# A change to a kernel

A Trainium2 kernel in raw Bass. Each change is traced through the code before it is run; then its result is given, and at the end why.

## The inputs

From the reference program:

~~~python
D_MODEL = 1024
BATCH = 1
SEQ = 256
DEPTH = 2
HEAD_DIM = 64
HEADS_PER_GROUP = 4
GROUP_WIDTH = HEADS_PER_GROUP * HEAD_DIM
N_MIXERS = 4
D_MIX = N_MIXERS * GROUP_WIDTH
MLA_Q_RANK = 192
MLA_KV_RANK = 128
MLA_NOPE_DIM = HEAD_DIM
MLA_ROPE_DIM = 32
MLA_V_DIM = HEAD_DIM
ROPE_THETA = 10000.0
Q_BLOCK = 128
MOBA_BLOCK = 256
MOBA_TOPK = 3
MOBA_Q_CHUNK = 32
CONV_WIDTH = 31
NUM_BUCKETS = 32
MAX_DISTANCE = 1024
NORM_EPS = 1e-6
COLS_MLA = MLA_Q_RANK + MLA_KV_RANK + MLA_ROPE_DIM
COLS_SB = 3 * GROUP_WIDTH
COLS_MOBA = 3 * GROUP_WIDTH
COLS_CONV = 2 * GROUP_WIDTH
COLS_GATE = D_MIX
D_IN_PROJ = COLS_MLA + COLS_SB + COLS_MOBA + COLS_CONV + COLS_GATE
SPLITS = [COLS_MLA, COLS_MLA + COLS_SB, COLS_MLA + COLS_SB + COLS_MOBA,
          COLS_MLA + COLS_SB + COLS_MOBA + COLS_CONV]
CHUNK = 64
N_MIXERS_2 = 2
GLA_HEADS = 4
GLA_DK = D_MODEL // 2
GLA_DV = D_MODEL
GLA_DK_HEAD = GLA_DK // GLA_HEADS
GLA_DV_HEAD = GLA_DV // GLA_HEADS
GLA_GATE_RANK = 16
MAX_REL = 128
def setup_inputs(seed=0):
    out = dict(first_inputs(seed))
    for name, value in second_inputs(seed + 1).items():
        if name != "x":
            out[name + "_2"] = value
    return out
def setup_inputs(seed=0):
    import zlib
    import numpy as np
    out = dict(_drawn_inputs(seed))
    spreads = {}
    factors = {'mla_q_norm_g': 5.222,
     'mla_kv_norm_g': 2.984,
     'conv_ln_b': 3.386,
     'gla_b_gk_2': 7.111,
     'gla_g_norm_2': 23.59,
     'att_b_in_2': 7.52,
     'att_rel_bias_2': 5.903}
    for name, (base, spread) in spreads.items():
        noise = np.random.default_rng([zlib.crc32(name.encode()), seed]).standard_normal(out[name].shape)
        drawn = base * np.exp(spread * noise) if base else spread * noise
        out[name] = __import__('jax').numpy.asarray(drawn.astype(out[name].dtype))
    for name, factor in factors.items():
        out[name] = (out[name] * factor).astype(out[name].dtype)
    return out
~~~

## The kernel

This version passes the check below. Parts that the changes do not touch are left out, as marked.

~~~python
from contextlib import ExitStack
import math
import concourse.bass as bass
from concourse import mybir
import numpy as np
F32 = mybir.dt.float32
U32 = mybir.dt.uint32
I32 = mybir.dt.int32
ALU = mybir.AluOpType
ACT = mybir.ActivationFunctionType
P = 128
S = 256
NT = S // P
D = 1024
KC = D // P
DEPTH = 2
EPS = 1e-6
ROOT_GUESS = 0x5F3759DF
H = 4
HD = 64
QR, KVR, RD = 192, 128, 32
# ... lines 22 to 25 left out
GW = H * HD
TAPS = 31
# ... lines 28 to 34 stand in the diff
T1 = U1 // SLOTS
ORDER = "wwawawwawwawawwa" "wawawawa" "wwawwa"
W_AT = [n for n, c in enumerate(ORDER) if c == "w"]
A_AT = [n for n, c in enumerate(ORDER) if c == "a"]
# ... lines 39 to 49 left out
CHUNK = 64
GLA = 512
GLA_SCALE = float(GLA // H) ** -0.5
ALPHA = (2.0 * DEPTH) ** 0.25
LN_EPS = 1e-5
ATT_H = 16
# ... lines 56 to 62 stand in the diff
N_FF0 = N_GLA + NG
N_ATT = N_FF0 + 2 * GROUPS + 15
N_FF1 = N_ATT + 16
# ... lines 66 to 74 stand in the diff
    def at(self, layer, k):
        return layer * self.per + k if self.per else k
class Chain:
    def __init__(self, eng, sem):
        self.eng, self.sem, self.base, self.n = eng, sem, 0, 0
    def enter(self, turn, per):
        self.start, self.per = self.base + self.n, per
        self.base, self.n = self.start + turn * per, 0
    def leave(self, turns):
        assert self.n == self.per, ("steps in the loop", self.n)
        self.base, self.n = self.start + turns * self.per, 0
    def do(self, ins):
        ins.then_inc(self.sem, 1)
        self.n += 1
    def pass_waits(self):
        self.eng.sem_inc(self.sem, 1)
        self.n += 1
    def sync(self, back=0):
        self.eng.wait_ge(self.sem, self.base + self.n - back)
def build(nc, x, units, cols, small, post_g, consts, onehot, rel_bias, ccol, colb_in, ada_rows,
          ln_rows, low_in, gk_in, att_line, v_row, out):
    with ExitStack() as ctx:
        def sb(name, shape, dt=F32):
            return ctx.enter_context(nc.sbuf_tensor(name, shape, dt))
        def sem(name):
            return ctx.enter_context(nc.semaphore(name))
        def event(name, per):
            return Event(sem(name), per)
        bank = [ctx.enter_context(nc.psum_tensor(f"bank{i}", [P, 512], F32)) for i in range(8)]
        G, A = bank[:4], bank[4:]
        OB = (G[0:2], A[1:3])
# ... lines 106 to 110 left out
        raw = sb("raw", [P, SLOTS, UNIT])
        xt = sb("xt", [P, NT, D])
        xs = sb("xs", [P, NT, D])
        hT = sb("hT", [P, KC, S])
        gateT = sb("gateT", [P, KC, S])
        yT = sb("yT", [P, KC, S])
        ada = sb("ada", [P, 6 * D])
# ... lines 118 to 131 left out
        cact = sb("cact", [P, KC])
# ... lines 133 to 145 left out
        bst = sb("bst", [P, NT, 12])
        bag = sb("bag", [P, NT, 2])
        colb = sb("colb", [P, NCOLB])
        wlow = sb("wlow", [P, KC, 16])
        wgk = sb("wgk", [17, GLA])
        arena = sb("arena", [P, ARENA])
# ... lines 152 to 162 left out
            return view
        view1 = views()
# ... lines 165 to 171 stand in the diff
        cT = view1(3, S)
        qn = view1(NT, H, QD)
        kn = view1(NT, H, QD)
        va = view1(NT, H, HD)
        qT = view1(H, S)
# ... lines 177 to 180 left out
        vBC = view1(NT, 2 * GW)
        spl = view1(1536)
        lbeta = view1(1536)
        nl = view1(1536)
# ... lines 185 to 216 stand in the diff
        bcur = view4(4)
        qk4 = view4(2, 2, S)
        v4 = view4(NT, GW)
        rr_dram = nc.dram_tensor("rr_scratch", (H, 384), F32, kind="Internal").ap()
        landed = [sem(f"landed{i}") for i in range(SLOTS)]
        used = [sem(f"used{i}") for i in range(SLOTS)]
# ... lines 223 to 263 left out
        z_conv = event("z_conv", 2)
        sso_ready = event("sso_ready", 1)
# ... lines 266 to 277 stand in the diff
        qkm_ready, vg_ready, gate_ready = sem("qkm_ready"), sem("vg_ready"), sem("gate_ready")
        attp_ready, att_ready, kep_ready, ken_ready = (sem(n) for n in ("attp_ready", "att_ready", "kep_ready", "ken_ready"))
# ... lines 280 to 287 stand in the diff
        qa_ready, ka_ready = event("qa_ready", 2), event("ka_ready", 2)
        v4_ready, oq_ready = event("v4_ready", 2), event("oq_ready", 1)
        def wait_landed(eng, turns, n):
            eng.wait_ge(landed[n % SLOTS], 16 * (turns + n // SLOTS + 1))
        def wait_used(eng, turns, n):
            eng.wait_ge(used[n % SLOTS], turns + n // SLOTS + 1)
# ... lines 294 to 296 left out
        def _(sp):
            sp.dma_start(xt[:], x.rearrange("a (t p) d -> p (a t) d", p=P)).then_inc(x_in, 16)
            sp.dma_start(kst[:], consts).then_inc(const_in, 16)
            sp.dma_start(oneh[:], onehot).then_inc(rel_in, 16)
            sp.dma_start(cact[:], ccol).then_inc(rel_in, 16)
            for s in range(SLOTS):
                sp.dma_start(raw[:, s, :], units[s, :, :]).then_inc(landed[s], 16)
            with sp.Fori(1, N_UNITS // SLOTS) as i:
                for s in range(SLOTS):
                    sp.wait_ge(used[s], i)
                    sp.dma_start(raw[:, s, :], units[i * SLOTS + s, :, :]).then_inc(landed[s], 16)
# ... lines 308 to 311 left out
        def _(pool):
            pool.memset(zeros[:], 0.0).then_inc(zeros_ready, 1)
            pool.memset(relb[:], 1.0).then_inc(ones_ready, 1)
            def layer_vectors(l):
# ... lines 316 to 319 left out
                pool.dma_start(gb[:], post_g[l, :, :].to_broadcast([P, D])).then_inc(layer_in.sem, 16)
# ... lines 321 to 323 left out
            pool.dma_start(colb[:], colb_in).then_inc(colb_ready, 16)
# ... lines 325 to 329 left out
            pool.dma_start(zline[:], bass.AP(rr_dram.tensor, 0, [[1, P], [384, H], [1, S]])).then_inc(line_in, 16)
            pool.wait_ge(line_in, 16)
            pool.tensor_copy(moba_bias[:], zline[:, :, ::-1]).then_inc(bias_ready, 1)
# ... lines 333 to 339 stand in the diff
            def norm_rows(s):
# ... lines 341 to 362 stand in the diff
                head_biases(qd + 1)
            norm_rows(3)
        @block.scalar
        def _(act):
# ... lines 367 to 381 left out
            act.activation(cact[:], cact[:], ACT.Silu).then_inc(cact_ready, 1)
            act.wait_ge(x_in, 16)
            act.wait_ge(const_in, 16)
            with act.Fori(0, DEPTH) as l:
# ... lines 386 to 401 left out
                for t in range(NT):
                    ch.do(act.activation(cn[:, t, 0:QR], mu[:, t, 0:QR], ACT.Square, accum_out=ss[:, t:t + 1]))
                    last = act.activation(cn[:, t, QR:], mu[:, t, QR:QR + KVR], ACT.Square,
# ... lines 405 to 470 left out
                for i, u in enumerate((U_O2, U_O3)):
                    wait_used(act, T1 * l, u)
                    for t in range(NT):
                        last = act.activation(xs[:, t, i * 512:(i + 1) * 512], OB[i][t][:], ACT.Square,
# ... lines 475 to 477 left out
                last.then_inc(sso_ready.sem, 1)
# ... lines 479 to 487 left out
            def relu_group(turns, n, k):
                wait_used(act, turns, n)
                act.activation(relu[:, k], A[0][:], ACT.Relu).then_inc(relu_ready.sem, 1)
# ... lines 491 to 502 stand in the diff
            act.activation(low[0:16, :], A[1][0:16, 0:S], ACT.Copy).then_inc(low_ready, 1)
            act.wait_ge(lgp_ready, 1)
            for t in range(NT):
                ch.do(act.activation(las[:, t, :], A[t][:], ACT.Abs))
# ... lines 507 to 509 left out
            act.activation(las[:], las[:], ACT.Ln, bias=1.0).then_inc(las_ready, 1)
            act.wait_ge(cump_ready, 1)
            for g in range(2):
                act.activation(cum[:, 2 * g:2 * g + 2, :], A[g][:], ACT.Copy).then_inc(cum_ready, 1)
            act.wait_ge(cum_ready, 2)
            act.activation(epos[:], cum[:], ACT.Exp).then_inc(decay_ready, 1)
            act.activation(eneg[:], cum[:], ACT.Exp, scale=-1.0).then_inc(decay_ready, 1)
            for h in range(H):
                for c in range(S // CHUNK):
                    e = (c + 1) * CHUNK
                    act.activation(eend[:, h, e - CHUNK:e], cum[:, h, e - CHUNK:e], ACT.Exp, scale=-1.0,
                                   bias=cum[:, h, e - 1:e]).then_inc(decay_ready, 1)
# ... lines 522 to 525 left out
            def gates(g0):
                for g in (g0, g0 + 1):
                    wait_used(act, 0, N_GLA + GW_AT[8 + g])
# ... lines 529 to 534 left out
            for g in range(2):
                act.activation(state[:, 0, 2 * g:2 * g + 2, :], G[g][:], ACT.Copy).then_inc(st0_ready, 1)
# ... lines 537 to 543 left out
            relu_groups(N_FF0, 9)
# ... lines 545 to 551 stand in the diff
            def four_heads(qd, more=True):
# ... lines 553 to 560 left out
                    keys(qd + 1)
# ... lines 562 to 571 stand in the diff
        @block.vector
        def _(dve):
# ... lines 574 to 588 left out
            def ada_unit(l, a):
                n, c0 = A_AT[a], 2 * (a % 4)
                wait_landed(dve, T1 * l, n)
                dst = ada[:, bass.ds((3 * l + a // 4) * D, D)]
                for i in range(2):
                    w = raw[:, n % SLOTS, i * D:(i + 1) * D]
                    cc = cact[:, c0 + i:c0 + i + 1]
                    if c0 + i == 0:
                        ins = dve.tensor_scalar(dst, w, cc, None, ALU.mult)
                    else:
                        if i == 0:
                            wait_used(dve, T1 * l, A_AT[a - 1])
                        ins = dve.scalar_tensor_tensor(dst, w, cc, dst, ALU.mult, ALU.add)
                    if i == 0:
                        ch.do(ins)
                        ch.sync()
                    else:
                        ins.then_inc(used[n % SLOTS], 1)
            def taps(j0, j1):
                for j in range(j0, j1):
                    for c in range(2):
                        w = col[:, C_DWW + 31 * c + j:C_DWW + 31 * c + j + 1]
                        if j == 0:
                            ins = dve.tensor_scalar(cacc[:, c, :], xg[:, c, 0:S], w,
                                                    col[:, C_DWB + c:C_DWB + c + 1], ALU.mult, ALU.add)
                        else:
                            ch.sync(1 if c == 0 or j0 < j < TAPS - 1 else 0)
                            ins = dve.scalar_tensor_tensor(cacc[:, c, :], xg[:, c, j:j + S], w, cacc[:, c, :],
# ... lines 617 to 805 left out
            def coefficients(lay):
                dve.wait_ge(modc_psum.sem, modc_psum.at(lay, 1))
# ... lines 808 to 810 left out
                dve.wait_ge(modc_used.sem, modc_used.at(lay, 1))
# ... lines 812 to 823 left out
                        ch.do(dve.tensor_tensor(ucoef[:, s, 1, :], tmp[:], sh, ALU.add))
# ... lines 825 to 834 stand in the diff
                    else:
                        ch.do(ins)
            def stage_input(s):
                for q in range(2, 4):
                    dve.wait_ge(tp_ready.sem, tp_ready.at(s, q + 1))
                    for i in range(2):
# ... lines 841 to 884 stand in the diff
                    ch.do(dve.bn_aggr(bag[:, t, :], bst[:, t, :]))
                ch.sync()
                dve.tensor_scalar(ms[:, 0:2], bag[:, :, 1], LN_EPS, None, ALU.add).then_inc(ms_ready.sem, 1)
                inv_root(RE + 2 + s, 2)
                for t in range(NT):
                    dve.tensor_scalar(xs[:, t, :], xt[:, t, :], bag[:, t, 0:1], rs[:, t:t + 1], ALU.subtract,
                                      ALU.mult).then_inc(xn_ready.sem, 1)
            def x_rows(s):
                dve.wait_ge(xn_ready.sem, xn_ready.at(s, 2))
# ... lines 894 to 897 left out
                dve.tensor_tensor(xt[:], xt[:], ln_row[:, 1, :].unsqueeze(1).to_broadcast([P, NT, D]), ALU.add).then_inc(xu_ready.sem, 1)
            def square(s, g, k):
                dve.wait_ge(relu_ready.sem, relu_ready.at(s // 2, g + 1))
                dve.tensor_tensor(hid[:, k], relu[:, k], relu[:, k], ALU.mult).then_inc(hid_ready.sem, 1)
            def hidden_sums(s, g, k):
                a = [[hid[:, k, c, t * P:(t + 1) * P] for c in range(2)] for t in range(NT)]
                dve.wait_ge(hid_ready.sem, hid_ready.at(s // 2, g + 1))
                ch.do(dve.tensor_tensor(hsum[:, k, 0], a[1][0], a[1][1], ALU.add))
                ch.do(dve.tensor_tensor(hsum[:, k, 2], a[0][0], a[1][0], ALU.subtract))
                ch.sync(1)
                ch.do(dve.tensor_tensor(hsum[:, k, 1], hsum[:, k, 0], a[0][0], ALU.subtract))
                ch.sync()
                dve.tensor_tensor(hsum[:, k, 3], a[0][1], hsum[:, k, 1], ALU.subtract).then_inc(hsum_ready.sem, 1)
            def weight_sums(turns, n, k):
                b = [[raw[:, n % SLOTS, c * D + h * 512:c * D + (h + 1) * 512] for h in range(2)] for c in range(2)]
                w = wsum[k]
                wait_landed(dve, turns, n)
                ch.do(dve.tensor_tensor(w[:, 0], b[0][1], b[0][0], ALU.subtract))
                ch.do(dve.tensor_tensor(w[:, 2], b[1][1], b[0][1], ALU.subtract))
                ch.sync(1)
                ch.do(dve.tensor_tensor(w[:, 1], b[1][1], w[:, 0], ALU.subtract))
                ch.sync()
                dve.tensor_tensor(w[:, 3], w[:, 1], b[1][0], ALU.subtract).then_inc(wsum_ready.sem, 1)
            def seven_sums(last):
                p = [b[:] for b in SB]
                c = [[ytmp[:, t, h * 512:(h + 1) * 512] for h in range(2)] for t in range(NT)]
                wait_used(dve, 0, last)
                ch.do(dve.tensor_copy(c[0][0], p[0]))
                ch.sync()
                ch.do(dve.tensor_tensor(c[0][1], c[0][0], p[5], ALU.add))
                ch.do(dve.tensor_tensor(c[0][0], c[0][0], p[1], ALU.add))
                ch.sync(1)
                ch.do(dve.tensor_tensor(c[1][0], c[0][1], p[6], ALU.add))
                ch.do(dve.tensor_tensor(c[0][1], c[0][1], p[4], ALU.add))
                ch.sync(1)
                ch.do(dve.tensor_tensor(c[1][1], c[1][0], p[4], ALU.add))
# ... lines 934 to 936 left out
            def half_residual(s, h):
                lay, g = s // 2, s % 2
# ... lines 939 to 975 stand in the diff
                for g in range(2):
                    b, c = G[2 * i + g][:].rearrange("p (h s) -> p h s", h=2), slice(2 * g, 2 * g + 2)
                    if i == 0:
                        for dst, e in ((qf, epos), (qb, eneg)):
                            dve.scalar_tensor_tensor(dst[:, c, :], b, GLA_SCALE, e[:, c, :], ALU.mult, ALU.mult).then_inc(qkm_ready, 1)
                    else:
# ... lines 982 to 988 stand in the diff
                for i, m in enumerate((lower, upper)):
                    if i:
                        dve.wait_ge(att_ready, 2 * t + 1)
                    dve.copy_predicated(att[:, :, t, :], m.unsqueeze(1).to_broadcast([P, H, P]),
                                        A[2 * t + i][:].rearrange("p (h q) -> p h q", h=H)).then_inc(att_ready, 1)
            for c, (b0, b1) in ((1, G[2:4]), (2, G[0:2])):
# ... lines 995 to 999 left out
                for h in range(H):
                    e = (c + 1) * CHUNK - 1
                    dve.scalar_tensor_tensor(state[:, c, h, :], state[:, c - 1, h, :], epos[:, h, e:e + 1],
# ... lines 1003 to 1009 stand in the diff
            for t in range(NT):
# ... lines 1011 to 1013 left out
            for q in range(4):
                dve.wait_ge(ogp_ready, q + 1)
                for i in range(2):
                    c = 2 * q + i
# ... lines 1018 to 1052 stand in the diff
                h0 = HE + H * qd
                def scores_max(j):
                    head_max(h0, j, (A[1], A[2]), tcur[:, j, :], 1.0, True)
# ... lines 1056 to 1061 left out
                if more:
                    queries(qd + 1)
# ... lines 1064 to 1095 stand in the diff
            def unit_t(turns, n, act_t, b, stage=None):
                s = n % SLOTS
                wait_landed(pe, turns, n)
                for c in range(2):
                    for k in range(KC):
                        if c == 0 and stage is not None:
                            wait_input(stage, k)
                        mm = pe.matmul(b[:, c * S:(c + 1) * S], raw[:, s, k * 256 + c * P:k * 256 + (c + 1) * P],
                                       act_t[:, k, :], start=(k == 0), stop=(k == KC - 1))
                mm.then_inc(used[s], 1)
            def unit_n(turns, n, act_t, banks, half, width=512):
                s = n % SLOTS
                wait_landed(pe, turns, n)
# ... lines 1109 to 1113 left out
                mm.then_inc(used[s], 1)
# ... lines 1115 to 1308 left out
            def seven_products(s, turns, n, g, k, stop=False):
                b = [[raw[:, n % SLOTS, c * D + h * 512:c * D + (h + 1) * 512] for h in range(2)] for c in range(2)]
                a = [[hid[:, k, c, t * P:(t + 1) * P] for c in range(2)] for t in range(NT)]
                w = wsum[k]
                def product(i, x, y):
                    return pe.matmul(SB[i][:], x, y, start=False, stop=stop)
                wait_landed(pe, turns, n)
                pe.wait_ge(hid_ready.sem, hid_ready.at(s // 2, g + 1))
                product(0, a[0][0], b[0][0])
                product(1, a[0][1], b[1][0])
                pe.wait_ge(hsum_ready.sem, hsum_ready.at(s // 2, g + 1))
                product(2, hsum[:, k, 3], b[1][1])
                pe.wait_ge(wsum_ready.sem, wsum_ready.at(s // 2, g + 1))
                product(4, hsum[:, k, 0], w[:, 0])
# ... lines 1323 to 1340 stand in the diff
                unit_t(turns, n, hT, A[0])
            def net(s, n0, per):
                step = per // 3
# ... lines 1344 to 1363 stand in the diff
            pe.wait_ge(gla_in, 32)
            pe.wait_ge(u_dve.sem, 4)
            for k in range(KC):
# ... lines 1367 to 1441 left out
            for w in range(4):
                unit_n(0, N_GLA + GW_AT[12 + w], yT, G[2 * (w % 2):2 * (w % 2) + 2], w // 2)
            stage_input(1, xs)
            pe.wait_ge(zeros_ready, 1)
            net(1, N_FF0, 9)
# ... lines 1447 to 1454 stand in the diff
                                       raw[:, n % SLOTS, k * GW:(k + 1) * GW], start=(k == 0), stop=(k == KC - 1))
                mm.then_inc(used[n % SLOTS], 1)
# ... lines 1457 to 1477 left out
            def four_heads(qd, more=True):
                h0 = HE + H * qd
                pe.wait_ge(qa_ready.sem, qa_ready.at(qd, 2))
# ... lines 1481 to 1487 stand in the diff
                turn(h0, 0, (A[3], A[0]), True)
                turn(h0, 1, (A[3], A[0]), True)
                two_scores(h0, 2)
# ... lines 1491 to 1497 stand in the diff
                turn(h0, 2, (A[3], A[0]), True)
# ... lines 1499 to 1502 left out
                else:
                    pe.wait_ge(oq_ready.sem, H - 1)
                    wait_landed(pe, 0, N_ATT + 14)
# ... lines 1506 to 1509 left out
                    out_part(N_ATT + 13, G[3], 1, 0, 4, start=True).then_inc(used[(N_ATT + 13) % SLOTS], 1)
            wait_input(2, 1)
            unit_t(0, N_ATT, hT, G[0], 2)
# ... lines 1513 to 1519 stand in the diff
                mm = out_part(N_ATT + 14, G[t], t, 6, 8, stop=True)
            mm.then_inc(used[(N_ATT + 14) % SLOTS], 1)
            unit_n(0, N_ATT + 15, yT, G[2:4], 1)
# ... lines 1523 to 1556 left out
def t_unit(w, c0):
    return w[:, c0:c0 + 256].reshape(KC, P, 256).transpose(1, 0, 2).reshape(P, UNIT)
def n_unit(w, c0, half, width=512):
# ... lines 1560 to 1562 left out
def ada_unit(w, a):
    return w[2 * (a % 4) * P:(2 * (a % 4) + 2) * P, (a // 4) * D:(a // 4 + 1) * D].reshape(2, P, D).transpose(1, 0, 2).reshape(P, UNIT)
# ... lines 1565 to 1569 left out
def lay_out(i):
# ... lines 1571 to 1576 left out
    for l in range(DEPTH):
# ... lines 1578 to 1595 left out
        uq = np.zeros((2 * P, H * QD), np.float32)
        uq[:QR] = i["mla_w_uq"][l]
# ... lines 1598 to 1604 stand in the diff
    ws += [t_unit(w, 2 * GLA + D + 256 * c) for c in range(4)]
    ws += [n_unit(wo, 512 * c, half) for half in range(2) for c in range(2)]
    part = [None] * NG
    for n, u in zip(GW_AT + GA_AT, ws + ada1[:AG]):
# ... lines 1609 to 1628 left out
    b_ada, b_in = i["b_ada_2"].reshape(DEPTH, 6, D), i["att_b_in_2"][0].reshape(3, D)
    ln_g, ln_b = i["ln_g_2"].reshape(2 * DEPTH, D), i["ln_b_2"].reshape(2 * DEPTH, D)
    qk = np.stack([b_in[0].reshape(H, 2, P), b_in[1].reshape(H, 2, P)], 1)
    colb = np.concatenate([columns(b_ada[:, [0, 1, 3, 4]].reshape(-1)), columns(ln_g[:3].reshape(-1)),
                           columns(ln_b[:3].reshape(-1)), columns(i["gla_g_norm_2"][0].reshape(-1)),
                           columns(qk.reshape(-1))], 1)
    low = i["gla_w_in_2"][0][:, 2 * GLA + 2 * D:]
    rb = i["att_rel_bias_2"][0]
    line = rb[:, np.clip(np.arange(384) - (P - 1), -P, P) + P]
    return {
# ... lines 1639 to 1645 stand in the diff
    }
# ... lines 1647 to 1655 left out
~~~

## The check

Each version is built for the chip and then run in the instruction-level simulator with its race detector on. The run must end, and the outputs must be finite and agree with the reference within bounds. A version can fail by a data race, a semaphore race, a deadlock, NaN or inf, wrong values, a read of memory that it has not written, or a refusal by the build. The simulator fills memory that was never written with NaN and refuses most reads of bytes that still belong to an earlier tile.

## Change 1, to the kernel above

~~~diff
--- before.py
+++ after.py
@@ -28,7 +28,7 @@
 NB = 32
 NEG = -3.0e38
 UNIT = 2048
-SLOTS = 3
+SLOTS = 5
 W1 = 18
 A1 = 12
 U1 = W1 + A1
@@ -56,7 +56,7 @@
 GROUPS = 16
 B_ADA, B_LNG, B_LNB, B_GN, B_QK = 0, 64, 88, 112, 120
 NCOLB = 136
-ARENA = 25200
+ARENA = 21104
 AG = 9
 NG = 16 + AG
 N_GLA = DEPTH * U1
@@ -66,9 +66,10 @@
 SEVEN = GROUPS - 1
 GW_AT = [w + w // 2 for w in range(16)]
 GA_AT = [3 * a + 2 for a in range(AG - 1)] + [NG - 1]
+ADA_1 = [N_GLA + n for n in GA_AT] + [N_FF0 + 3 + 3 * g for g in range(SEVEN - 1)] + [N_FF0 + 2 + 3 * (SEVEN - 1)]
 RE = 4 * DEPTH
 HE = 8 * DEPTH
-ACT_STEPS, DVE_STEPS, ATT_STEPS = 20, 185, 20
+ACT_STEPS, DVE_STEPS = 20, 185
 class Event:
     def __init__(self, sem, per):
         self.sem, self.per = sem, per
@@ -165,7 +166,6 @@
         col = view1(NCOL)
         sm = view1(NSMALL)
         gb = view1(D)
-        zline = view1(H, S)
         moba_bias = view1(H, S)
         mu = view1(NT, MLA_IN)
         cn = view1(NT, QR + KVR)
@@ -185,32 +185,31 @@
         th = view1(2, S)
         xg = view1(2, TAPS - 1 + S)
         cacc = view1(2, S)
-        cnat = view1(NT, GW)
-        zT = view1(2, S)
+        zline = view1(H, S)
+        cnat = zline[:, 0:2, :]
+        zT = zline[:, 2:4, :]
         view2 = views()
-        gate_row = view2(DEPTH, 2, D)
+        gate_row = view2(3, D)
         ln_row = view2(2, D)
         shsc = view2(4 * KC)
         ucoef = view2(4, 2, KC)
         ytmp = view2(NT, D)
-        stay = 4 * D + 2 * D + 4 * KC + 8 * KC + NT * D
+        stay = 3 * D + 2 * D + 4 * KC + 8 * KC + NT * D
         view3 = views(stay)
         low = view3(S)
-        la = view3(NT, GLA)
-        las = view3(NT, GLA)
-        cum = view3(H, S)
+        state = view3(3, H, S)
+        la, las = (state[:, i].rearrange("p h s -> p (h s)").rearrange("p (t d) -> p t d", t=NT) for i in range(2))
+        cum = state[:, 2]
         epos, eneg, eend = view3(H, S), view3(H, S), view3(H, S)
         qf, qb, kf, kb, ke = (view3(H, S) for _ in range(5))
         ken = view3(NT, H, P)
         vg = yT.rearrange("p k s -> p (k s)").rearrange("p (t d) -> p t d", t=NT)
         att = view3(H, NT, P)
-        state = view3(3, H, S)
         view4 = views(stay)
         hsum = view4(3, 4, P)
         relu = view4(3, 2, S)
         hid = view4(3, 2, S)
-        tbias = view4(ATT_H, S)
-        tline = view4(ATT_H, S)
+        tline = view4(H, S)
         tcur = view4(H, S)
         vrow = view4(D)
         vcur = view4(GW)
@@ -266,12 +265,12 @@
         zeros_ready, low_ones, att_zero = sem("zeros_ready"), sem("low_ones"), sem("att_zero")
         colb_ready, gla_in, row_in, lnrow_in, line2_in = (sem(n) for n in (
             "colb_ready", "gla_in", "row_in", "lnrow_in", "line2_in"))
-        tb_ready = event("tb_ready", 3)
+        tb_ready = sem("tb_ready")
         modc_psum, modr_psum = event("modc_psum", 1), event("modr_psum", 2)
         modc_used, coef_ready, gate_used = event("modc_used", 1), event("coef_ready", 1), event("gate_used", 2)
         tp_ready = event("tp_ready", 4)
         u_act, u_dve = event("u_act", 4), event("u_dve", 4)
-        y_half = event("y_half", 1)
+        y_part = event("y_part", 3)
         xn_ready, xu_ready = event("xn_ready", 2), event("xu_ready", 1)
         lowp_ready, low_ready, lgp_ready, las_ready = (sem(n) for n in ("lowp_ready", "low_ready", "lgp_ready", "las_ready"))
         la_ready, cump_ready, cum_ready, decay_ready = (sem(n) for n in ("la_ready", "cump_ready", "cum_ready", "decay_ready"))
@@ -280,8 +279,10 @@
         stp_ready, st0_ready, st_ready = sem("stp_ready"), sem("st0_ready"), sem("st_ready")
         og_psum, og_sq, og_ready, ogp_ready, yg_ready = (sem(n) for n in (
             "og_psum", "og_sq", "og_ready", "ogp_ready", "yg_ready"))
-        relu_ready, hid_ready = event("relu_ready", GROUPS), event("hid_ready", GROUPS)
+        relu_ready, hid_ready = event("relu_ready", GROUPS + 1), event("hid_ready", GROUPS + 1)
         hsum_ready, wsum_ready, seven_ready = event("hsum_ready", SEVEN), event("wsum_ready", SEVEN), event("seven_ready", 1)
+        last_up = event("last_up", 1)
+        GATE_ROW = {(0, 0): 0, (0, 1): 1, (1, 0): 0, (1, 1): 2}
         wsum = [b[:].rearrange("p a b -> p (a b)").rearrange("p (i n) -> p i n", i=4) for b in (yT, gateT, xs)]
         SB = G + A[1:4]
         bc_ready, cur_ready = event("bc_ready", 1), event("cur_ready", 2)
@@ -333,7 +334,7 @@
             for l in range(1, DEPTH):
                 layer_vectors(l)
             pool.wait_ge(x_new.sem, 2 * DEPTH + 2)
-            pool.dma_start(gate_row[:].rearrange("p l g d -> p (l g d)"), ada_rows.to_broadcast([P, 4 * D])).then_inc(row_in, 16)
+            pool.dma_start(gate_row[:].rearrange("p r d -> p (r d)"), ada_rows[:, 0:3 * D].to_broadcast([P, 3 * D])).then_inc(row_in, 16)
             pool.dma_start(ln_row[:].rearrange("p g d -> p (g d)"), ln_rows[0, :, :].to_broadcast([P, 2 * D])).then_inc(lnrow_in, 16)
             pool.memset(low[0:32, :], 1.0).then_inc(low_ones, 1)
             pool.memset(att[:], 0.0).then_inc(att_zero, 1)
@@ -341,22 +342,26 @@
                 pool.wait_ge(xu_ready.sem, xu_ready.at(s - 1, 1))
                 pool.dma_start(ln_row[:].rearrange("p g d -> p (g d)"), ln_rows[s, :, :].to_broadcast([P, 2 * D])).then_inc(lnrow_in, 16)
             norm_rows(1)
-            pool.dma_start(tline[:], bass.AP(att_line.tensor, 0, [[1, P], [384, ATT_H], [1, S]])).then_inc(line2_in, 16)
+            pool.wait_ge(xn_ready.sem, xn_ready.at(0, 2))
+            pool.dma_start(gate_row[:, 0, :], ada_rows[:, 3 * D:].to_broadcast([P, D])).then_inc(row_in, 16)
             pool.dma_start(vrow[:], v_row.to_broadcast([P, D])).then_inc(line2_in, 16)
-            pool.wait_ge(line2_in, 32)
-            pool.tensor_copy(tbias[:], tline[:, :, ::-1]).then_inc(tb_ready.sem, 1)
-            pool.wait_ge(tb_ready.sem, 1)
-            pool.memset(tbias[0:CHUNK, :, S - CHUNK:], NEG).then_inc(tb_ready.sem, 1)
-            pool.wait_ge(tb_ready.sem, 2)
+            def head_lines(qd):
+                pool.dma_start(tline[:], bass.AP(att_line.tensor, 384 * H * qd, [[1, P], [384, H], [1, S]])).then_inc(line2_in, 16)
             def projection_biases(qd):
-                pool.tensor_copy(bcur[:], colb[:, bass.ds(B_QK + 4 * qd, 4)]).then_inc(bc_ready.sem, 1)
+                pool.tensor_copy(bcur[:], colb[:, B_QK + 4 * qd:B_QK + 4 * qd + 4]).then_inc(bc_ready.sem, 1)
             def head_biases(qd):
-                pool.tensor_copy(vcur[:], vrow[:, bass.ds(GW * qd, GW)]).then_inc(cur_ready.sem, 1)
-                pool.tensor_copy(tcur[:], tbias[:, bass.ds(H * qd, H), :]).then_inc(cur_ready.sem, 1)
+                pool.tensor_copy(vcur[:], vrow[:, GW * qd:GW * (qd + 1)]).then_inc(cur_ready.sem, 1)
+                pool.wait_ge(line2_in, 16 * (qd + 2))
+                pool.tensor_copy(tcur[:], tline[:, :, ::-1]).then_inc(tb_ready, 1)
+                pool.wait_ge(tb_ready, qd + 1)
+                pool.memset(tcur[0:CHUNK, :, S - CHUNK:], NEG).then_inc(cur_ready.sem, 1)
+                if qd < H - 1:
+                    head_lines(qd + 1)
+            head_lines(0)
             projection_biases(0)
             head_biases(0)
             norm_rows(2)
-            with pool.Fori(0, H - 1) as qd:
+            for qd in range(H - 1):
                 pool.wait_ge(nm_ready.sem, HE + H * qd + 1)
                 projection_biases(qd + 1)
                 pool.wait_ge(nm_ready.sem, HE + H * qd + H)
@@ -491,12 +496,13 @@
             def relu_groups(n0, per):
                 step = per // 3
                 relu_group(0, n0, 0)
-                with act.Fori(0, 4) as i:
-                    for k in range(3):
-                        relu_group(step * i, n0 + 1 + step * k, (k + 1) % 3)
-                for g in range(12, SEVEN - 1):
+                for g in range(SEVEN - 1):
                     relu_group(0, n0 + 1 + step * g, (g + 1) % 3)
-                relu_group(0, n0 + step * SEVEN, SEVEN % 3)
+                n, k = n0 + step * SEVEN, SEVEN % 3
+                act.wait_ge(last_up.sem, last_up.at(n0 == N_FF1, 1))
+                act.activation(relu[:, k, 0], A[0][:, 0:S], ACT.Relu).then_inc(relu_ready.sem, 1)
+                wait_used(act, 0, n)
+                act.activation(relu[:, k, 1], A[0][:, S:2 * S], ACT.Relu).then_inc(relu_ready.sem, 1)
             stage_input(0)
             act.wait_ge(lowp_ready, 1)
             act.wait_ge(low_ones, 1)
@@ -545,7 +551,7 @@
             stage_input(2)
             def keys(qd):
                 act.wait_ge(bc_ready.sem, bc_ready.at(qd, 1))
-                wait_used(act, qd, N_ATT + 1)
+                wait_used(act, 0, N_ATT + 3 * qd + 1)
                 for c in range(2):
                     act.activation(qk4[:, 1, c, :], G[1][:, c * S:(c + 1) * S], ACT.Identity, bias=bcur[:, 2 + c:3 + c],
                                    scale=1.0).then_inc(ka_ready.sem, 1)
@@ -562,10 +568,8 @@
                 head_copy(h0, 2, (A[3], A[0]), True)
                 head_copy(h0, 3, (A[3], A[0]), True)
             keys(0)
-            with act.Fori(0, H - 1) as qd:
-                ch.enter(qd, H)
+            for qd in range(H - 1):
                 four_heads(qd)
-            ch.leave(H - 1)
             four_heads(H - 1, more=False)
             stage_input(3)
             relu_groups(N_FF1, 6)
@@ -825,10 +829,10 @@
                 ch.sync()
                 dve.sem_inc(coef_ready.sem, 1)
             def gate_rows(lay):
-                dve.wait_ge(row_in, 16)
+                dve.wait_ge(row_in, 16 * (lay + 1))
                 for r, (g, h, b) in enumerate(zip((0, 0, 1, 1), (0, 1, 0, 1), ROWB[lay])):
                     dve.wait_ge(modr_psum.sem, modr_psum.at(lay, 1 + r // 3))
-                    row = gate_row[:, lay, g, h * 512:(h + 1) * 512]
+                    row = gate_row[:, GATE_ROW[lay, g], h * 512:(h + 1) * 512]
                     ins = dve.scalar_tensor_tensor(row, b[:], 1.0, row, ALU.add, ALU.add)
                     if r % 2:
                         ins.then_inc(gate_used.sem, 1)
@@ -841,44 +845,58 @@
                         c = 2 * q + i
                         dve.tensor_scalar(hT[:, c, :], TB[s][q][:, i * S:(i + 1) * S], ucoef[:, s, 0, c:c + 1],
                                           ucoef[:, s, 1, c:c + 1], ALU.mult, ALU.add).then_inc(u_dve.sem, 1)
-            def ada_unit_1(turns, n, idx):
-                wait_landed(dve, turns, n)
-                dst = ada[:, bass.ds(idx * 256, 256)]
-                for k in range(KC):
-                    w = raw[:, n % SLOTS, k * 256:(k + 1) * 256]
-                    if k == 0:
-                        ins = dve.tensor_scalar(dst, w, cact[:, 0:1], None, ALU.mult)
+            def ada_unit_1(n, idx):
+                c0 = 2 * (idx % 4)
+                wait_landed(dve, 0, n)
+                dst = ada[:, idx // 4 * D:(idx // 4 + 1) * D]
+                for i in range(2):
+                    w = raw[:, n % SLOTS, i * D:(i + 1) * D]
+                    cc = cact[:, c0 + i:c0 + i + 1]
+                    if c0 + i == 0:
+                        ins = dve.tensor_scalar(dst, w, cc, None, ALU.mult)
                     else:
+                        if i == 0:
+                            wait_used(dve, 0, ADA_1[idx - 1])
+                        ins = dve.scalar_tensor_tensor(dst, w, cc, dst, ALU.mult, ALU.add)
+                    if i == 0:
+                        ch.do(ins)
                         ch.sync()
-                        ins = dve.scalar_tensor_tensor(dst, w, cact[:, k:k + 1], dst, ALU.mult, ALU.add)
-                    if k < KC - 1:
-                        ch.do(ins)
                     else:
                         ins.then_inc(used[n % SLOTS], 1)
-            def deep_norm(s, first, last):
+            def residual(s, first, last):
                 lay, g = s // 2, s % 2
                 dve.wait_ge(gate_used.sem, gate_used.at(lay, g + 1))
                 if s > 0:
                     dve.wait_ge(xu_ready.sem, xu_ready.at(s - 1, 1))
                 for h in range(2):
-                    if h == 1:
-                        wait_used(dve, 0, last)
-                    elif first is not None:
-                        wait_used(dve, 0, first)
-                    else:
-                        dve.wait_ge(y_half.sem, y_half.at(lay, 1))
+                    wait_used(dve, 0, (first, last)[h])
                     c = slice(h * 512, (h + 1) * 512)
                     for t in range(NT):
-                        ch.do(dve.tensor_tensor(ytmp[:, t, c], G[2 * h + t][:], gate_row[:, lay, g, c], ALU.mult))
+                        ch.do(dve.tensor_tensor(ytmp[:, t, c], G[2 * h + t][:], gate_row[:, GATE_ROW[lay, g], c], ALU.mult))
                     for t in range(NT):
                         ch.sync(1)
-                        if first is None:
-                            ch.do(dve.tensor_tensor(xt[:, t, c], xt[:, t, c], ytmp[:, t, c], ALU.add))
-                        else:
-                            ch.do(dve.scalar_tensor_tensor(xt[:, t, c], xt[:, t, c], ALPHA, ytmp[:, t, c], ALU.mult, ALU.add))
+                        ch.do(dve.scalar_tensor_tensor(xt[:, t, c], xt[:, t, c], ALPHA, ytmp[:, t, c], ALU.mult, ALU.add))
                     for t in range(NT):
                         ch.sync(1)
                         ch.do(dve.bn_stats(bst[:, t, 6 * h:6 * h + 6], xt[:, t, c]))
+            def last_residual(s, last):
+                lay, g = s // 2, s % 2
+                for t in range(NT):
+                    for h in range(2):
+                        c = slice(h * 512, (h + 1) * 512)
+                        if 2 * t + h < 3:
+                            dve.wait_ge(y_part.sem, y_part.at(lay, 2 * t + h + 1))
+                        else:
+                            wait_used(dve, 0, last)
+                        ch.do(dve.tensor_tensor(ytmp[:, t, c], G[2 * h + t][:], gate_row[:, GATE_ROW[lay, g], c], ALU.mult))
+                    for h in range(2):
+                        c = slice(h * 512, (h + 1) * 512)
+                        ch.sync(1)
+                        ch.do(dve.tensor_tensor(xt[:, t, c], xt[:, t, c], ytmp[:, t, c], ALU.add))
+                    for h in range(2):
+                        ch.sync(1)
+                        ch.do(dve.bn_stats(bst[:, t, 6 * h:6 * h + 6], xt[:, t, h * 512:(h + 1) * 512]))
+            def deep_norm(s):
                 ch.sync()
                 ch.pass_waits()
                 for t in range(NT):
@@ -939,37 +957,41 @@
                 c = slice(h * 512, (h + 1) * 512)
                 dve.wait_ge(seven_ready.sem, seven_ready.at(lay, 1))
                 for t in range(NT):
-                    ch.do(dve.tensor_tensor(ytmp[:, t, c], ytmp[:, t, c], gate_row[:, lay, g, c], ALU.mult))
+                    ch.do(dve.tensor_tensor(ytmp[:, t, c], ytmp[:, t, c], gate_row[:, GATE_ROW[lay, g], c], ALU.mult))
                 for t in range(NT):
                     ch.sync(1)
                     ch.do(dve.scalar_tensor_tensor(xt[:, t, c], xt[:, t, c], ALPHA, ytmp[:, t, c], ALU.mult, ALU.add))
                 ch.sync()
-            def last_groups(s, n0, per):
+            def groups(s, n0, per):
                 step, lay = per // 3, s // 2
-                for g in range(12, SEVEN - 1):
+                square(s, 0, 0)
+                hidden_sums(s, 0, 0)
+                for g in range(SEVEN - 1):
                     weight_sums(0, n0 + 2 + step * g, g % 3)
                     square(s, g + 1, (g + 1) % 3)
                     hidden_sums(s, g + 1, (g + 1) % 3)
                     if per == 9:
-                        ada_unit_1(0, n0 + 3 + step * g, AG + g)
+                        ada_unit_1(ADA_1[AG + g], AG + g)
                 n = n0 + 1 + step * (SEVEN - 1)
                 weight_sums(0, n, (SEVEN - 1) % 3)
                 if per == 9:
-                    ada_unit_1(0, n + 1, AG + SEVEN - 1)
+                    ada_unit_1(ADA_1[AG + SEVEN - 1], AG + SEVEN - 1)
                 dve.wait_ge(gate_used.sem, gate_used.at(lay, 2))
                 dve.wait_ge(xu_ready.sem, xu_ready.at(s - 1, 1))
                 seven_sums(n)
-                half_residual(s, 0)
-                square(s, SEVEN, SEVEN % 3)
-                half_residual(s, 1)
+                k = SEVEN % 3
+                for c in range(2):
+                    dve.wait_ge(relu_ready.sem, relu_ready.at(lay, SEVEN + 1 + c))
+                    dve.tensor_tensor(hid[:, k, c], relu[:, k, c], relu[:, k, c], ALU.mult).then_inc(hid_ready.sem, 1)
+                    half_residual(s, c)
             coefficients(0)
             stage_input(0)
             gate_rows(0)
-            ada_unit_1(0, N_GLA + GA_AT[0], 0)
+            ada_unit_1(ADA_1[0], 0)
             dve.wait_ge(las_ready, 1)
             for t in range(NT):
                 dve.scalar_tensor_tensor(la[:, t, :], A[t][:], 0.0, las[:, t, :], ALU.min, ALU.subtract).then_inc(la_ready, 1)
-            ada_unit_1(0, N_GLA + GA_AT[1], 1)
+            ada_unit_1(ADA_1[1], 1)
             for i, u in enumerate((1, 3)):
                 wait_used(dve, 0, N_GLA + GW_AT[u])
                 dve.wait_ge(decay_ready, 18 if i else 2)
@@ -982,7 +1004,7 @@
                         for dst, e in ((kf, eneg), (kb, epos), (ke, eend)):
                             dve.tensor_tensor(dst[:, c, :], b, e[:, c, :], ALU.mult).then_inc(qkm_ready, 1)
             for a in (2, 3):
-                ada_unit_1(0, N_GLA + GA_AT[a], a)
+                ada_unit_1(ADA_1[a], a)
             dve.wait_ge(att_zero, 1)
             for t in range(NT):
                 dve.wait_ge(attp_ready, t + 1)
@@ -1003,7 +1025,7 @@
                                              (b0, b1)[h // 2][:, (h % 2) * S:(h % 2 + 1) * S], ALU.mult,
                                              ALU.add).then_inc(st_ready, 1)
             for a in (4, 5):
-                ada_unit_1(0, N_GLA + GA_AT[a], a)
+                ada_unit_1(ADA_1[a], a)
             dve.wait_ge(og_sq, 8)
             dve.tensor_scalar(ms[:], ss[:], 1.0 / S, EPS, ALU.mult, ALU.add).then_inc(ms_ready.sem, 1)
             inv_root(RE + 1, 8)
@@ -1018,35 +1040,27 @@
                     dve.scalar_tensor_tensor(yT[:, c, :], G[q][:, i * S:(i + 1) * S], colb[:, B_GN + c:B_GN + c + 1],
                                              gateT[:, c, :], ALU.mult, ALU.mult).then_inc(yg_ready, 1)
             for a in (6, 7):
-                ada_unit_1(0, N_GLA + GA_AT[a], a)
-            deep_norm(0, N_GLA + GW_AT[14], N_GLA + GW_AT[15])
+                ada_unit_1(ADA_1[a], a)
+            residual(0, N_GLA + GW_AT[14], N_GLA + GW_AT[15])
+            deep_norm(0)
             stage_input(1)
-            ada_unit_1(0, N_GLA + GA_AT[8], 8)
+            ada_unit_1(ADA_1[8], 8)
             x_rows(0)
-            square(1, 0, 0)
-            hidden_sums(1, 0, 0)
-            with dve.Fori(0, 4) as i:
-                ch.enter(i, 3 * (KC + 5))
-                for k in range(3):
-                    weight_sums(3 * i, N_FF0 + 2 + 3 * k, k)
-                    square(1, 3 * i + 1 + k, (k + 1) % 3)
-                    hidden_sums(1, 3 * i + 1 + k, (k + 1) % 3)
-                    ada_unit_1(3 * i, N_FF0 + 3 + 3 * k, AG + 3 * i + k)
-            ch.leave(4)
-            last_groups(1, N_FF0, 9)
-            deep_norm(1, None, N_ATT - 1)
+            groups(1, N_FF0, 9)
+            last_residual(1, N_ATT - 1)
+            deep_norm(1)
             coefficients(1)
             stage_input(2)
             x_rows(1)
             def queries(qd):
                 dve.wait_ge(bc_ready.sem, bc_ready.at(qd, 1))
-                wait_used(dve, qd, N_ATT)
+                wait_used(dve, 0, N_ATT + 3 * qd)
                 for c in range(2):
                     dve.tensor_scalar(qk4[:, 0, c, :], G[0][:, c * S:(c + 1) * S], bcur[:, c:c + 1], HD_SCALE,
                                       ALU.add, ALU.mult).then_inc(qa_ready.sem, 1)
             def value_rows(qd):
                 dve.wait_ge(cur_ready.sem, cur_ready.at(qd, 2))
-                wait_used(dve, qd, N_ATT + 2)
+                wait_used(dve, 0, N_ATT + 3 * qd + 2)
                 for t in range(NT):
                     dve.tensor_tensor(v4[:, t, :], G[2][:, t * GW:(t + 1) * GW], vcur[:], ALU.add).then_inc(v4_ready.sem, 1)
             def four_heads(qd, more=True):
@@ -1064,32 +1078,23 @@
                 head_norm(h0, 2)
                 head_norm(h0, 3)
                 dve.wait_ge(pv_ready.sem, h0 + H)
-                dve.tensor_scalar(yT[:, bass.ds(2 * qd, 2), :], G[3][:].rearrange("p (c s) -> p c s", c=2), 1.0, None,
+                dve.tensor_scalar(yT[:, 2 * qd:2 * qd + 2, :], G[3][:].rearrange("p (c s) -> p c s", c=2), 1.0, None,
                                   ALU.mult).then_inc(oq_ready.sem, 1)
                 if more:
                     value_rows(qd + 1)
             queries(0)
             gate_rows(1)
             value_rows(0)
-            with dve.Fori(0, H - 1) as qd:
-                ch.enter(qd, ATT_STEPS)
+            for qd in range(H - 1):
                 four_heads(qd)
-            ch.leave(H - 1)
             four_heads(H - 1, more=False)
-            deep_norm(2, N_FF1 - 2, N_FF1 - 1)
+            residual(2, N_FF1 - 2, N_FF1 - 1)
+            deep_norm(2)
             stage_input(3)
             x_rows(2)
-            square(3, 0, 0)
-            hidden_sums(3, 0, 0)
-            with dve.Fori(0, 4) as i:
-                ch.enter(i, 3 * 6)
-                for k in range(3):
-                    weight_sums(2 * i, N_FF1 + 2 + 2 * k, k)
-                    square(3, 3 * i + 1 + k, (k + 1) % 3)
-                    hidden_sums(3, 3 * i + 1 + k, (k + 1) % 3)
-            ch.leave(4)
-            last_groups(3, N_FF1, 6)
-            deep_norm(3, None, N_FF1 + 2 * GROUPS - 1)
+            groups(3, N_FF1, 6)
+            last_residual(3, N_FF1 + 2 * GROUPS - 1)
+            deep_norm(3)
             x_rows(3)
         @block.tensor
         def _(pe):
@@ -1323,18 +1328,26 @@
                 product(6, hsum[:, k, 2], w[:, 2])
                 product(5, hsum[:, k, 1], w[:, 1])
                 product(3, a[1][1], w[:, 3]).then_inc(used[n % SLOTS], 1)
-            def second_product(s, n, g, k):
+            def last_group(s, n):
+                k = SEVEN % 3
                 wait_landed(pe, 0, n)
-                pe.wait_ge(hid_ready.sem, hid_ready.at(s // 2, g + 1))
+                pe.wait_ge(relu_ready.sem, relu_ready.at(s // 2, SEVEN))
+                for c in range(2):
+                    for i in range(KC):
+                        mm = pe.matmul(A[0][:, c * S:(c + 1) * S], raw[:, n % SLOTS, i * 256 + c * P:i * 256 + (c + 1) * P],
+                                       hT[:, i, :], start=(i == 0), stop=(i == KC - 1))
+                    mm.then_inc((last_up.sem, used[n % SLOTS])[c], 1)
+                n += 1
+                wait_landed(pe, 0, n)
                 pe.wait_ge(seven_ready.sem, seven_ready.at(s // 2, 1))
-                for h in range(2):
+                for c in range(2):
+                    pe.wait_ge(hid_ready.sem, hid_ready.at(s // 2, SEVEN + 1 + c))
                     for t in range(NT):
-                        for c in range(2):
+                        for h in range(2):
                             mm = pe.matmul(G[2 * h + t][:], hid[:, k, c, t * P:(t + 1) * P],
-                                           raw[:, n % SLOTS, c * D + h * 512:c * D + (h + 1) * 512],
-                                           start=c == 0, stop=c == 1)
-                    if h == 0:
-                        mm.then_inc(y_half.sem, 1)
+                                           raw[:, n % SLOTS, c * D + h * 512:c * D + (h + 1) * 512], start=c == 0, stop=c == 1)
+                            if c == 1 and 2 * t + h < 3:
+                                mm.then_inc(y_part.sem, 1)
                 mm.then_inc(used[n % SLOTS], 1)
             def first_product(s, turns, n, g):
                 pe.wait_ge(relu_ready.sem, relu_ready.at(s // 2, g))
@@ -1344,20 +1357,13 @@
                 unit_t(0, n0, hT, A[0], s)
                 for b in SB:
                     pe.matmul(b[:], zeros[:, 0:P], zeros[:], start=True, stop=False)
-                with pe.Fori(0, 4) as i:
-                    for k in range(3):
-                        n = n0 + 1 + step * k
-                        first_product(s, step * i, n, 3 * i + k + 1)
-                        seven_products(s, step * i, n + 1, 3 * i + k, k)
-                for g in range(12, SEVEN - 1):
+                for g in range(SEVEN - 1):
                     n = n0 + 1 + step * g
                     first_product(s, 0, n, g + 1)
                     seven_products(s, 0, n + 1, g, g % 3)
                 n = n0 + 1 + step * (SEVEN - 1)
                 seven_products(s, 0, n, SEVEN - 1, (SEVEN - 1) % 3, True)
-                n += step - 1
-                first_product(s, 0, n, SEVEN)
-                second_product(s, n + 1, SEVEN, SEVEN % 3)
+                last_group(s, n + step - 1)
             modulation(0)
             pe.wait_ge(x_new.sem, 2 * DEPTH + 2)
             stage_input(0, xt)
@@ -1447,8 +1453,8 @@
             modulation(1)
             stage_input(2, xs)
             def value_unit(qd):
-                n = N_ATT + 2
-                wait_landed(pe, qd, n)
+                n = N_ATT + 3 * qd + 2
+                wait_landed(pe, 0, n)
                 for t in range(NT):
                     for k in range(KC):
                         mm = pe.matmul(G[2][:, t * GW:(t + 1) * GW], hT[:, k, t * P:(t + 1) * P],
@@ -1481,7 +1487,7 @@
                 pe.wait_ge(ka_ready.sem, ka_ready.at(qd, 2))
                 two_scores(h0, 0)
                 if more:
-                    unit_t(qd + 1, N_ATT, hT, G[0])
+                    unit_t(0, N_ATT + 3 * (qd + 1), hT, G[0])
                 else:
                     pe.wait_ge(oq_ready.sem, 2)
                     unit_n(0, N_ATT + 12, yT, G[0:2], 0)
@@ -1491,7 +1497,7 @@
                 pe.wait_ge(v4_ready.sem, v4_ready.at(qd, 2))
                 two_values(h0, 0)
                 if more:
-                    unit_t(qd + 1, N_ATT + 1, hT, G[1])
+                    unit_t(0, N_ATT + 3 * (qd + 1) + 1, hT, G[1])
                 else:
                     wait_landed(pe, 0, N_ATT + 13)
                     out_part(N_ATT + 13, G[2], 0, 0, 4, start=True)
@@ -1513,7 +1519,7 @@
             unit_t(0, N_ATT + 1, hT, G[1])
             value_unit(0)
             pe.wait_ge(gate_used.sem, 4)
-            with pe.Fori(0, H - 1) as qd:
+            for qd in range(H - 1):
                 four_heads(qd)
             four_heads(H - 1, more=False)
             for t in range(NT):
@@ -1598,7 +1604,7 @@
         small.append(np.concatenate([
             uq.reshape(2, P, H * QD).transpose(1, 0, 2).reshape(P, 768), i["mla_w_ukv"][l],
             i["conv_pw_w"][l].reshape(2, P, GW).transpose(1, 0, 2).reshape(P, 512)], 1))
-    ada1 = [t_unit(i["w_ada_2"][1], 256 * a) for a in range(6 * D // 256)]
+    ada1 = [ada_unit(i["w_ada_2"][1], a) for a in range(6 * D // 256)]
     w, wo = i["gla_w_in_2"][0], i["gla_w_out_2"][0]
     ws = [t_unit(w, 256 * c) for c in range(4)]
     ws += [n_unit(w, 2 * GLA + 512 * c, half) for c in range(2) for half in range(2)]
@@ -1639,7 +1645,7 @@
         "x": i["x"], "units": np.stack(units), "cols": np.stack(cols), "small": np.stack(small),
         "post_g": i["post_norm_g"][:, None, :], "consts": constants(), "onehot": bucket_lines(),
         "rel_bias": i["rel_bias"], "ccol": columns(i["c_2"][0]),
-        "colb": colb, "ada_rows": b_ada[:, [2, 5]].reshape(1, 4 * D), "ln_rows": np.stack([ln_g, ln_b], 1).reshape(4, 1, 2 * D),
+        "colb": colb, "ada_rows": np.stack([b_ada[0, 2], b_ada[0, 5], b_ada[1, 5], b_ada[1, 2]]).reshape(1, 4 * D), "ln_rows": np.stack([ln_g, ln_b], 1).reshape(4, 1, 2 * D),
         "low": low.reshape(KC, P, 16).transpose(1, 0, 2).reshape(P, KC * 16),
         "gk": np.concatenate([i["gla_w_gk2_2"][0], i["gla_b_gk_2"]], 0), "att_line": line,
         "v_row": b_in[2][None],
~~~

### Trace

1. Hunks, in order.
 - Constants: `SLOTS` 3 to 5, `ARENA` 25200 to 21104, new `ADA_1`, no `ATT_STEPS`.
 - Arena views: `zline` holds `cnat`/`zT`; `gate_row` has 3 rows; `la`, `las`, `cum` lie in `state`; `tbias` goes, `tline`/`tcur` hold 4 heads.
 - Semaphores: `tb_ready` is plain, `y_part` replaces `y_half`, `relu_ready`/`hid_ready` count 17 per net, `last_up` is new.
 - Pool: a second gate row DMA, per-quad `head_lines`, reordered `head_biases`.
 - Scalar: unrolled ReLU groups, last one in halves of `A[0]`; unrolled heads.
 - Vector: `ada_unit_1` by row pairs, `residual`/`last_residual`/`deep_norm`, unrolled `groups`.
 - Tensor: `last_group`, unrolled loops.
 - Host: `ada_unit` for layer 1, reordered `ada_rows`.

2. Unit arithmetic. `N_GLA` = 60, `N_FF0` = 85, `N_ATT` = 85+32+15 = 132, `N_FF1` = 148, end 180. 180/5 = 36 turns exactly, and `T1` = 30/5 = 6 turns per layer, also exact. Strides of 9, 6 and 3 units do not divide by 5, but those loops are now Python loops with turns 0 and absolute n, so `n % SLOTS` is right each trip.

3. Space. `raw` grows by 2*2048*4 = 16384 bytes and the arena shrinks by 4096*4 = 16384: net zero. `stay` = 3072+2048+32+64+2048 = 7264. view3 takes 256+3072+3072+5120+1024+1024 = 13568, to 20832, under 21104. view4 takes 9476. The view1 total depends on left-out lines and cannot be formed.

4. Can `state` overwrite live `la`, `las`, `cum`? Scalar writes `state[:, 0]` after its own `cump_ready` wait, by which PE has read `la`. Vector reads `las` before it writes `state[:, 1]`, and the `ch.sync()` in `ada_unit_1(ADA_1[1], 1)` between the two waits for a later Vector instruction. `state[:, 2]` is written by Vector after `dve.wait_ge(decay_ready, 18 if i else 2)`; 2+16 = 18 covers every `Exp` that reads `cum`. Closed for the printed readers.

5. `cnat` and `zT` over `zline`: the Pool copy into `moba_bias` is the last reader and raises `bias_ready`. Whether the conv writers follow a wait on it stands in left-out lines; no finding.

6. Gate rows. Host order b[0,2], b[0,5], b[1,5], b[1,2] matches `GATE_ROW`: rows 0, 1, 2 first, then row 0 reloaded. The reload waits `xn_ready.at(0, 2)`, after `residual(0, ...)` has read row 0. `gate_rows(1)` waits `row_in` 32. Orderly.

7. `ada_unit_1`, 24 units. idx 0 has c0 = 0 and uses `tensor_scalar`; idx 1 has c0 = 2 and waits for `ADA_1[0]`; idx 23 waits for `ADA_1[22]`. `ADA_1` has 9+14+1 = 24 entries, the last N_FF0+44, which equals `n + 1` with n = n0+43. Could idx 0 overwrite `ada` under `modulation(0)`? `gate_rows(0)` has already waited for `modr_psum` 2.

8. Pool, in issue order after `norm_rows(1)`: wait on `xn_ready`; DMA into `gate_row[:, 0, :]`; `pool.dma_start(vrow[:], v_row...).then_inc(line2_in, 16)`; `head_lines(0)`, a DMA into `tline` that adds 16 more; `projection_biases(0)`, which copies `colb` into `bcur`; then `head_biases(0)`.

9. What orders the first read of `vrow`? The first line of `head_biases(0)` is `pool.tensor_copy(vcur[:], vrow[:, GW * qd:GW * (qd + 1)])`. The wait, `pool.wait_ge(line2_in, 16 * (qd + 2))`, is 32 for qd = 0 and is the next line, after that copy. The removed block had `pool.wait_ge(line2_in, 32)` ahead of all `head_biases` calls; its replacement protects only the `tline` copy.

10. Might another wait cover it? Between the `vrow` DMA and the copy Pool issues one DMA and the `bcur` copy, with no wait. The only printed increments that speak for `vrow` are on `line2_in`. The same issuing queue does not help: the Trainium skill's page on DMA says the order a kernel author has is the completion semaphore, and puts about 2 µs of fixed cost on a transfer. The copy of `vrow[:, 0:256]` is therefore unordered against the DMA's write: a data race. For qd = 1 to 3 earlier waits have passed 32, so only the first trip is bare.

11. What would the early read see? `vrow` lies at 6656 to 7680 past `stay`, over the old `qf`/`qb`, which hold finite GLA data. So unwritten memory or NaN is not the likely first report; stale biases would go into `vcur`, and the unordered pair itself is what the detector sees.

12. The rest of the head path: the `tline` copy is awaited by `tb_ready` qd+1 before the memset of `tcur` and before the next `head_lines`. `line2_in` reaches 48, 64, 80 for qd 1, 2, 3. Consistent.

13. Last group counts: ReLU makes 1+14+2 = 17, `hid_ready` 15+2 = 17, and the waits at 16 and 17 match. `y_part` follows banks G[0], G[2], G[1], as `last_residual` reads them, with `used` for G[3].

14. `last_up` is raised after the c = 0 columns of `A[0]`; PE goes straight on to write columns 256 to 511 of the same bank. Scalar meanwhile reads `A[0][:, 0:S]` behind `last_up` only. Do disjoint columns save it? The Trainium skill's PSUM page says collisions go by bank and quadrant, disjoint columns included, and its rule is to guard by bank. Nothing holds PE's second half back, so this is a second unordered pair, later in the run.

15. Slot reuse with five slots: could `wsum[g % 3]` be overwritten early? `weight_sums(g)` follows `square(g)`, whose `relu_ready` g+1 needs PE's up product for g. That product is issued after `seven_products(g-2)`, and matmuls complete in program order, so group g-3 is finished.

16. Weighing: the `vrow` copy is bare on every schedule and comes first, at the start of the feed-forward net; the half-bank read of `A[0]` comes at that net's end. Both are unordered pairs, the first on the same bytes, the second on one PSUM bank. No count mismatch or deadlock was found. The forecast is a data race, first on `vrow`.

Verdict before the run: it fails with a data race (chance of passing: 4 in 100).

### Result

The version failed with a data race.

~~~text
RaceCondition: Single-core race (core 0)
READ(arena) without proper synchronization with prior op WRITE(arena) that updates line2_in to 16, but this READ only waited on line2_in >= 0. The prior op is SDMA packets on SWDGE queue 0 (qPoolDynamic) engines 0,1,2,3,4,5,6,7,8,9,10,11,12,13,14,15 (#16 on engine 0).
Prior Instruction I-142 :  PL DMACopy out=[dt.float32@arena_set+13920:[[21104, 128], [1, 1024]]] in=[dt.float32@v_row_dram_set:[[0, 128], [1, 1024]]] queue=qPoolDynamic mode=Copy oob_is_err=True cce_op=AluOpType.bypass single_packet=False ant_dge_precooked=False  update:S[line2_in]+=16
Current Instruction I-145 :  PL TensorCopy out=[dt.float32@arena_set+14944:[[21104, 128], [1, 256]]] in=[dt.float32@arena_set+13920:[[21104, 128], [1, 256]]]  update:S[cur_ready]++1
Prior Instruction Traceback:
  File 
~~~

## Trying a fix

Steps 9 and 10 hold: I-142 is the `vrow` DMA, raising `line2_in` to 16, and I-145 the `vcur` copy, having waited for 0. The traceback is cut. The repair moves the existing wait above that copy; at 32 it covers both outstanding transfers.

~~~diff
--- before.py
+++ after.py
@@ -351,6 +351,6 @@
                 pool.tensor_copy(bcur[:], colb[:, B_QK + 4 * qd:B_QK + 4 * qd + 4]).then_inc(bc_ready.sem, 1)
             def head_biases(qd):
+                pool.wait_ge(line2_in, 16 * (qd + 2))
                 pool.tensor_copy(vcur[:], vrow[:, GW * qd:GW * (qd + 1)]).then_inc(cur_ready.sem, 1)
-                pool.wait_ge(line2_in, 16 * (qd + 2))
                 pool.tensor_copy(tcur[:], tline[:, :, ::-1]).then_inc(tb_ready, 1)
                 pool.wait_ge(tb_ready, qd + 1)
~~~

With qd = 0 the wait for 32 needs both the `vrow` and the first `tline` transfer, and both are issued before it, so it cannot deadlock. Later targets 48, 64 and 80 are unchanged, as are all counts and the space total. The main risk is step 14's shared bank `A[0]`: its columns are disjoint, so a detector that goes by bytes would accept it, one that goes by banks would not. Left-out waits are a smaller risk. Chance of passing: 77 in 100.

The patched version failed with a data race.

~~~text
PsumBankConflict: PSUM bank conflict (core 0): Activation READ(bank4) and the earlier PE WRITE(bank4) both use PSUM bank 4, partitions 0-31, and nothing orders them: the earlier instruction is PE instruction #1437 and engine Activation is only synchronized with PE instructions through #1429. Two engines may not access one 2048-byte PSUM bank within the same 32-partition quadrant at the same time, reads included and whether or not their bytes overlap (here partitions 0-127 on PE and 0-127 on Activation): the bank is one single-ported RAM per partition and the hardware does not arbitrate. On trn2 the NEFF runs to completion and NRT reports TRAINIUM_NC_ERROR_TYPE_PSUM_COLLISION (NRT_EXEC_COMPLETED_WITH_ERR, code 1004), a colliding read can return corrupted data and a colliding Activation or DVE write is mostly dropped; measured for every pairing of a PE write, an Activation read or write and a DVE read or write in one block, clean across quadrants and across banks. Order the two with a semaphore wait, or put them on different banks. (neuron-cc's scheduler fences such pairs, in a pass co
~~~

### A second try, on top of the first

The first fault is gone; a second, which it hid, now shows, the one in step 14. Bank 4 is `A[0]`. In `last_group`, `last_up` follows the eight c = 0 matmuls; Activation is synchronized through PE #1429, and #1437, eight later, fits the last c = 1 matmul. The change's halved ReLU reads `A[0][:, 0:S]` behind `last_up` alone while PE may write the other columns of that bank. The message says disjoint bytes do not help. With both halves in `A[0]`, the c = 1 matmuls must wait for the first half's ReLU, which raises `relu_ready` to `SEVEN + 1` within its net. The seven `SB` banks still hold sums until `seven_sums` has read them, so no spare bank is free here without a wait, and a wait on the first half's ReLU keeps both halves in `A[0]`. The message's end is cut.

~~~diff
--- before.py
+++ after.py
@@ -1332,6 +1332,6 @@
                 k = SEVEN % 3
                 wait_landed(pe, 0, n)
-                pe.wait_ge(relu_ready.sem, relu_ready.at(s // 2, SEVEN))
                 for c in range(2):
+                    pe.wait_ge(relu_ready.sem, relu_ready.at(s // 2, SEVEN + c))
                     for i in range(KC):
                         mm = pe.matmul(A[0][:, c * S:(c + 1) * S], raw[:, n % SLOTS, i * 256 + c * P:i * 256 + (c + 1) * P],
~~~

For c = 0 the wait is still for 15, after group 14's ReLU; for c = 1 it is for 16, raised by the first half's read of `A[0]`. That read needs only `last_up`, so no cycle forms, and the second half's ReLU still waits for `used`. No count or space changes. `last_residual` reads each G bank after its last write. The remaining risk is a fault in the unrolled attention or left-out lines, which the stopped runs have not reached. Chance of passing: 84 in 100.

The patched version passed the check.

The pass confirms both orders in the simulator; the patched version was not run on a chip. Both faults are cured. The second wait gives up the overlap of the second half's matmuls with the first half's ReLU.

## Why change 1 failed

Two rules decide the case. The Trainium skill's DMA page orders a transfer's data for a reader only by its full completion increment, not by the issuing queue. Before the change, `pool.wait_ge(line2_in, 32)` stood ahead of every `head_biases` call. A chip could copy stale bytes into `vcur`, since a transfer has about 2 µs of fixed cost; no chip run is shown.

The rule that the PSUM message prints keeps two engines apart by bank and 32-partition quadrant, whatever the columns. Before the change, the last group's up product signalled only through `used`, after its whole write of `A[0]`, and the ReLU read the bank behind that.

The trace in hindsight. The forecast was right. Steps 8 to 10 decided the first failure: the statement order on Pool and the wait that follows the copy.

Step 14 holds as well. Its fault stayed hidden while the check stopped at `vrow`, and it was the next message once that race was gone. In the patched version the tensor engine begins the second half of `A[0]` only after the scalar engine has read the first.

The view1 total that step 3 leaves open, step 5, and the claims about `cump_ready` in step 4 and `modulation(0)` in step 7 rest on left-out lines; the passing run raises no objection there. Step 11's stale values were not observed.

To carry over. When a change replaces a block that held a DMA wait, list every buffer that wait covered and check that each one's first reader still stands after a wait for the full increment, not one line before it. When it splits a PSUM handoff into halves, check the order by bank and quadrant, not by column.
